# A change to a kernel

A Trainium2 kernel in raw Bass. Each change is traced through the code before it is run; then its result is given, and at the end why.

## The inputs

From the reference program:

~~~python
D_MODEL = 1024
BATCH = 1
SEQ = 256
DEPTH = 4
N_MIXERS = 3
N_FOX_LAYERS = (DEPTH + 2) // 3
N_HGRN_LAYERS = (DEPTH + 1) // 3
N_CONV_LAYERS = DEPTH // 3
FOX_HEADS = 16
FOX_HEAD_DIM = D_MODEL // FOX_HEADS
FOX_BLOCK = 128
FOX_IN_WIDTH = 3 * D_MODEL + FOX_HEADS
FORGET_BIAS_INIT = 1.0
HGRN_EXPAND = 128
HGRN_HEADS = D_MODEL // HGRN_EXPAND
HGRN_KEY_DIM = HGRN_EXPAND
HGRN_VAL_DIM = D_MODEL // HGRN_HEADS
HGRN_KEY_WIDTH = HGRN_HEADS * HGRN_KEY_DIM
HGRN_VAL_WIDTH = HGRN_HEADS * HGRN_VAL_DIM
HGRN_IN_WIDTH = 2 * HGRN_KEY_WIDTH + 2 * HGRN_VAL_WIDTH
HGRN_CHUNK = 64
CONV_WIDTH = 3
N_GROUPS = 4
EXPERTS_PER_GROUP = 8
N_EXPERTS = N_GROUPS * EXPERTS_PER_GROUP
TOP_K = 2
EXPERT_DIM = 256
DEEPNORM_ALPHA = (2 * DEPTH) ** 0.25
DEEPNORM_BETA = (8 * DEPTH) ** -0.25
LN_EPS = 1e-5
RMS_EPS = 1e-6
kernel_name = 'hybrid_fox_hgrn2_shortconv_hmoe_deepnorm'
_drawn_inputs = setup_inputs
def setup_inputs(seed: int = 0) -> dict:
    key = jax.random.key(seed)
    ks = jax.random.split(key, 22)
    d = D_MODEL
    return {
        'x': _normal(ks[0], (BATCH, SEQ, d), 1.0),
        'ln_mix_g': 1.0 + _normal(ks[1], (DEPTH, d), 0.02),
        'ln_mix_b': _normal(ks[2], (DEPTH, d), 0.02),
        'ln_ffn_g': 1.0 + _normal(ks[3], (DEPTH, d), 0.02),
        'ln_ffn_b': _normal(ks[4], (DEPTH, d), 0.02),
        'fox_w_in': _normal(ks[5], (N_FOX_LAYERS, d, FOX_IN_WIDTH), d ** -0.5),
        'fox_b_f': FORGET_BIAS_INIT + _normal(ks[6], (N_FOX_LAYERS, FOX_HEADS), 0.1),
        'fox_w_out': _normal(ks[7], (N_FOX_LAYERS, d, d), d ** -0.5 * DEEPNORM_BETA),
        'hgrn_w_in': _normal(ks[8], (N_HGRN_LAYERS, d, HGRN_IN_WIDTH), d ** -0.5),
        'hgrn_lb_logits': _normal(ks[9], (DEPTH, HGRN_KEY_WIDTH), 0.1),
        'hgrn_norm_g': 1.0 + _normal(ks[10], (N_HGRN_LAYERS, HGRN_VAL_DIM), 0.02),
        'hgrn_w_out': _normal(ks[11], (N_HGRN_LAYERS, HGRN_VAL_WIDTH, d), HGRN_VAL_WIDTH ** -0.5 * DEEPNORM_BETA),
        'conv_w_in': _normal(ks[12], (N_CONV_LAYERS, d, 3 * d), d ** -0.5),
        'conv_w': _normal(ks[13], (N_CONV_LAYERS, CONV_WIDTH, d), CONV_WIDTH ** -0.5),
        'conv_w_out': _normal(ks[14], (N_CONV_LAYERS, d, d), d ** -0.5 * DEEPNORM_BETA),
        'moe_w_group': _normal(ks[15], (DEPTH, d, N_GROUPS), d ** -0.5),
        'moe_b_group': _normal(ks[16], (DEPTH, N_GROUPS), 0.01),
        'moe_w_expert': _normal(ks[17], (DEPTH, d, N_EXPERTS), d ** -0.5),
        'moe_b_expert': _normal(ks[18], (DEPTH, N_EXPERTS), 0.01),
        'moe_w_gate': _normal(ks[19], (DEPTH, N_EXPERTS, d, EXPERT_DIM), d ** -0.5),
        'moe_w_up': _normal(ks[20], (DEPTH, N_EXPERTS, d, EXPERT_DIM), d ** -0.5),
        'moe_w_down': _normal(ks[21], (DEPTH, N_EXPERTS, EXPERT_DIM, d), EXPERT_DIM ** -0.5 * DEEPNORM_BETA),
    }
def setup_inputs(seed=0):
    import zlib
    import numpy as np
    out = dict(_drawn_inputs(seed))
    spreads = {}
    factors = {'fox_b_f': 3.877,
     'hgrn_lb_logits': 6.402,
     'hgrn_norm_g': 7.12,
     'moe_b_group': 8.0,
     'moe_b_expert': 8.0}
    for name, (base, spread) in spreads.items():
        noise = np.random.default_rng([zlib.crc32(name.encode()), seed]).standard_normal(out[name].shape)
        drawn = base * np.exp(spread * noise) if base else spread * noise
        out[name] = __import__('jax').numpy.asarray(drawn.astype(out[name].dtype))
    for name, factor in factors.items():
        out[name] = (out[name] * factor).astype(out[name].dtype)
    return out
~~~

## The kernel

This version passes the check below. Parts that the changes do not touch are left out, as marked.

~~~python
import math
from contextlib import ExitStack
import numpy as np
import concourse.bass as bass
from concourse import mybir
F32 = mybir.dt.float32
I32 = mybir.dt.int32
ACT = mybir.ActivationFunctionType
ALU = mybir.AluOpType
AX = mybir.AxisListType.X
P = 128
D = 1024
KD = D // P
T = 256
TC = T // P
DEPTH = 4
HEADS, HD = 16, 64
HH, HK = 8, 128
CW = 3
NG, EG = 4, 8
NE = NG * EG
ED = 256
FC = ED // P
HB = 512
NH = D // HB
# ... lines 26 to 28 left out
QE = 4
W = P // QE
NQ = NE // QE
NW = T // W
GU = 4
# ... lines 34 to 40 stand in the diff
MORE = (NW - 1) * NQ
FREE = 1
KINDS = [layer % 3 for layer in range(DEPTH)]
IN_UNITS = {0: 6, 1: 8, 2: 6}
WEIGHTS_FIRST = {0: range(4), 1: (2, 3), 2: range(6)}
HGRN_ORDER = [2, 3, 0, 1, 4, 5, 6, 7]
MIX_UNITS = {k: n + NH for k, n in IN_UNITS.items()}
MIX_AT = [sum(MIX_UNITS[KINDS[i]] + NQ * QU for i in range(l)) for l in range(DEPTH)]
MOE_AT = [MIX_AT[l] + MIX_UNITS[KINDS[l]] for l in range(DEPTH)]
PACKED = MOE_AT[-1] + NQ * QU
# ... lines 51 to 65 stand in the diff
    return at, nth
SLOT_OF, NTH = slot_plan()
LEVELS = [64, 32, 16, 8, 4, 2, 1]
NL = len(LEVELS) + 1
DIRECT = 3
NM = NL - DIRECT
def constants():
    i, j = np.arange(P)[:, None], np.arange(P)[None, :]
    parts = {
        "tri": i <= j, "ones": np.ones((P, P)), "strict": i < j,
        "alpha": np.eye(P) * ALPHA,
        "causal": np.concatenate([(j > i) * BIG, np.zeros((P, P)), (j > i) * BIG], 1),
        "iota": np.broadcast_to(np.arange(W) + 1, (P, W)),
        "eps": np.full((P, 1), LN_EPS),
        "rev": np.broadcast_to(EG - np.arange(EG), (P, EG)),
    }
    spans, masks = [], []
    for m in LEVELS:
        block_i, block_j = i // (2 * m), j // (2 * m)
        mid = block_j * 2 * m + m
        later = (j >= mid) & (i >= mid) & (i <= j)
# ... lines 87 to 103 stand in the diff
        self.of = {"A": 0, "V": 0}
        self.user, self.before = {}, {}
    def add(self, key, bank, drainer):
        self.no[key] = len(self.no) + 1
# ... lines 108 to 110 left out
        self.before[key] = self.user.get(bank)
        self.user[bank] = key
    def mark(self, name, banks):
        self.before[name] = [self.user[b] for b in banks if b in self.user]
# ... lines 115 to 188 left out
def build(nc, a, out):
    with ExitStack() as ctx:
        def sb(name, shape, dt=F32):
            return ctx.enter_context(nc.sbuf_tensor(name, shape, dt))
        def sem(name):
            return ctx.enter_context(nc.semaphore(name))
# ... lines 195 to 198 left out
        const = sb("const", [P, CONST.shape[1]])
        work = sb("work", [P, EARLY_AT + EARLY * UNIT])
        extra = work[:, O_AT + TC * D:]
        small = sb("small", [P, 512])
        w_router = sb("w_router", [P, KD, NG + NE])
        b_router = sb("b_router", [P, DEPTH, NG + NE])
        taps = sb("taps", [P, CW, KD])
        most = sb("most", [P, DEPTH], I32)
        psum = ctx.enter_context(nc.psum_tensor("psum", [P, 8, HB], F32))
        def table(name):
            return const[:, CONST_AT[name][0]:CONST_AT[name][1]]
# ... lines 210 to 217 stand in the diff
            if len(shape) == 1:
                return v
            names = "abcd"[:len(shape)]
            spec = f"p ({' '.join(names)}) -> p {' '.join(names)}"
            return v.rearrange(spec, **{k: s for k, s in zip(names[:-1], shape[:-1])})
        qa = region(work, 0, [HEADS, T])
        ka = region(work, 4096, [HEADS, T])
        v_sb = region(work, 8192, [TC, D])
        o_sb = region(work, O_AT, [TC, D])
        cum = region(work, O_AT, [2, T])
# ... lines 228 to 235 stand in the diff
        nmax = region(extra, 1952, [3, TC])
        rsum = region(extra, 1958, [2, TC])
        oT = region(work, 0, [KD, T])
        affine = region(work, EARLY_AT, [2, D])
        qT = region(work, 0, [HH, T])
        kT = region(work, 2048, [HH, T])
        fg = region(work, 4096, [TC, D])
        i_sb = region(work, 6144, [TC, D])
# ... lines 244 to 249 stand in the diff
        square = region(extra, 5888, [TC, P])
        norm_g = region(small, 384, [HK])
        ssq = region(small, 336, [TC, HH])
        ssq_t = region(small, 352, [TC, HH])
        rms = region(small, 368, [TC, HH])
        bT = region(work, 0, [KD, T])
# ... lines 256 to 268 stand in the diff
        lnv = region(small, 30, [TC])
        rstd = region(small, 32, [TC])
        nt = region(small, 34, [TC])
        nmr = region(small, 36, [TC])
        lg = region(small, 40, [TC, NG + NE])
# ... lines 274 to 285 left out
        w2 = region(small, 234, [TC])
        cmax = region(small, 236, [1])
        lb_in_sb = region(small, 240, [DEPTH, KD])
        lb_e = region(small, 272, [DEPTH, KD])
# ... lines 290 to 306 stand in the diff
        bank_filled = sem("bank_filled")
        drained_by = {"A": sem("drained_act"), "V": sem("drained_dve")}
        x_ready, z_ready = [sem(f"x_ready{c}") for c in range(TC)], sem("z_ready")
        nmr_ready, last_ready = sem("nmr_ready"), sem("last_ready")
        var_ready, seed_ready = sem("var_ready"), sem("seed_ready")
        ones_set = sem("ones_set")
        dve_step, act_step = sem("dve_step"), sem("act_step")
        lfz_ready, lfe_ready, lf_ready = sem("lfz_ready"), sem("lfe_ready"), sem("lf_ready")
        nmax_ready, p_ready = sem("nmax_ready"), sem("p_ready")
        fg_ready, log_ready = sem("fg_ready"), sem("log_ready")
        lbx_ready, lbe_ready, diag_ready = sem("lbx_ready"), sem("lbe_ready"), sem("diag_ready")
        sg_ready, qd_ready, kd_ready, sc_ready, ssq_ready, on_ready = (
            sem(n) for n in ("sg_ready", "qd_ready", "kd_ready", "sc_ready", "ssq_ready", "on_ready"))
        ssqe_ready, rms_seed = sem("ssqe_ready"), sem("rms_seed")
        pad_set, y_conv = sem("pad_set"), sem("y_conv")
        dge_ready, ege_ready, picked_ready, most_ready = (sem(n) for n in ("dge_ready", "ege_ready", "picked_ready", "most_ready"))
        cmax_ready = sem("cmax_ready")
        MOE = ("sel_ready", "gathered", "xw_ready", "silu_ready", "h_ready", "hT_filled", "hT_ready",
               "y0_ready", "y1_ready", "sel_made")
        first = {n: sem(f"{n}_1") for n in MOE}
        more = {n: sem(f"{n}_n") for n in MOE + ("combined", "shifted")}
        first["unit_used"], more["unit_used"] = unit_used, sem("unit_used_n")
        more_in = [sem(f"more_in{s}") for s in range(RING)]
        out_written = sem("out_written")
        def spare(sems):
            return FREE if sems is more else 0
        def filled(key):
            return bank_filled, FILLS.no[key]
        def drained(key):
# ... lines 336 to 343 left out
        def moe_used(l, v):
            return unit_used, NQ * QU * l + v + 1
# ... lines 346 to 361 left out
        def _(sp):
            def load(at, *unit):
                if unit == ("mix", 0, 0):
                    for s in range(PARTS):
                        cols = slice(s * UNIT // PARTS, (s + 1) * UNIT // PARTS)
                        sp.dma_start(slot(*unit)[:, cols], a["units"][at][:, cols]).then_inc(
                            part_in[s - 1] if s else unit_in[SLOT_OF[unit]], 16)
                elif unit[0] == "moe" and unit[2] == NQ * QU - 1:
                    for j in range(FC):
                        cols = slice(j * UNIT // FC, (j + 1) * UNIT // FC)
                        sp.dma_start(slot(*unit)[:, cols], a["units"][at][:, cols]).then_inc(
                            half_in if j else unit_in[SLOT_OF[unit]], 16)
                else:
                    sp.dma_start(slot(*unit), a["units"][at]).then_inc(unit_in[SLOT_OF[unit]], 16)
            def mixer(l):
                for m in range(MIX_UNITS[KINDS[l]]):
                    if m >= RING:
                        sp.wait_ge(*mix_used(l, m - RING))
                    elif l:
# ... lines 381 to 394 stand in the diff
                for v in range(NQ * QU):
                    if v < SLOTS:
                        slot_freed(l, v)
                    else:
                        sp.wait_ge(*moe_used(l, v - SLOTS))
                    load(MOE_AT[l] + v, "moe", l, v)
            def load_quad(l, q, u, to, into):
                sp.dma_start(to, a["units"][bass.ds(q * QU + (MOE_AT[l] + u), 1)].rearrange("n p c -> p (n c)")).then_inc(into, 16)
            def experts_more(l, runs):
                sp.wait_ge(unit_used, NQ * QU * (l + 1))
                with sp.Fori(0, NW - 1) as w:
                    with sp.Fori(0, NQ) as q:
# ... lines 407 to 414 stand in the diff
            for l in range(DEPTH):
                mixer(l)
                experts(l)
                runs = more_path(sp, l, runs, experts_more)
                sp.wait_ge(more["unit_used"], runs * (MORE * QU) + FREE)
            for c in range(TC):
                sp.wait_ge(last_ready, 2 * (c + 1))
                sp.dma_start(out[0, c * P:(c + 1) * P, :], x[:, c, :]).then_inc(out_written, 16)
            sp.wait_ge(out_written, 16 * TC)
        @block.gpsimd
        def _(pool):
# ... lines 426 to 433 left out
            def load_last_affine():
                l = DEPTH - 1
                pool.wait_ge(*moe_used(l, [v for v in range(NQ * QU) if SLOT_OF["moe", l, v] == RING][-1]))
                for g, name in enumerate(("ln_ffn_g", "ln_ffn_b")):
                    pool.dma_start(affine[:, g, :], a[name][l].partition_broadcast(P)).then_inc(last_in, 16)
            pool.dma_start(affine_t[:].rearrange("p j g k -> p (j g k)"), a["affine"]).then_inc(affine_in, 16)
            for l in range(DEPTH):
                kind, j = KINDS[l], KINDS[:l].count(KINDS[l])
                if kind == 0:
                    if l:
                        pool.wait_ge(x_ready[1], 4 * l - 2)
                    pool.dma_start(wf, a["fox_w_f"][j].rearrange("(k p) c -> p k c", p=P)).then_inc(wf_in, 16)
                    pool.dma_start(bf, a["fox_b_f"][j].partition_broadcast(P)).then_inc(wf_in, 16)
# ... lines 447 to 449 left out
                if l:
                    pool.wait_ge(*filled(("logits", l - 1)))
# ... lines 452 to 455 left out
                if kind == 0:
                    nc.gpsimd.memset(qa[64:66, :, :], 1.0).then_inc(ones_set, 1)
                    pool.wait_ge(*drained(("f", l)))
                    nc.gpsimd.memset(ka[64:66, :, :], 1.0).then_inc(ones_set, 1)
                    pool.wait_ge(ones_set, 2 * (j + 1))
                    pool.wait_ge(*drained(("cum", l)))
                    pool.dma_start(qa[65:66, :, :], cum[0:HEADS, 0:1, :]).then_inc(cum_in, 16)
                    pool.dma_start(ka[64:65, :, :], cum[0:HEADS, 1:2, :]).then_inc(cum_in, 16)
                elif kind == 1:
                    for h in range(HH):
                        pool.wait_ge(*drained(("E", l, h, TC - 1, 1)))
# ... lines 467 to 476 left out
        def _(pe):
            for s in (first["hT_filled"], more["hT_filled"], more["unit_used"], more["combined"]):
                pe.sem_inc(s, FREE)
            pe.wait_ge(const_in, 16)
            def free(key):
                before = FILLS.before[key]
                for b in before if isinstance(before, list) else [before] if before else []:
                    pe.wait_ge(*drained(b))
# ... lines 485 to 556 left out
            def attention(l, j):
# ... lines 558 to 572 left out
                pe.wait_ge(tables_in, 16)
# ... lines 574 to 579 left out
                pe.wait_ge(*drained(("q", l, 3)))
                pe.wait_ge(*drained(("k", l, 3)))
                pe.wait_ge(*drained(("v", l, 1, 1)))
                pe.wait_ge(cum_in, 32 * (j + 1))
                for h in range(HEADS + 3):
# ... lines 585 to 590 left out
                    if 2 <= h < HEADS + 2:
# ... lines 592 to 594 left out
                        pe.wait_ge(p_ready, j * HEADS + g + 1)
# ... lines 596 to 598 left out
                    if h >= 3:
# ... lines 600 to 602 left out
                        pe.wait_ge(*drained(("PT", l, g)))
# ... lines 604 to 608 left out
                o_transposes(l, lambda c: drained(("O", l, HEADS - 1)))
                free(("z banks", l))
                residual()
                pe.wait_ge(*drained(("oT", l, 1, 0)))
                pe.wait_ge(*drained(("oT", l, 1, 1)))
                output_projection(l, oT)
            def hgrn(l):
# ... lines 616 to 624 left out
                for c in range(TC):
                    for half in range(2):
                        pe.wait_ge(fg_ready, TC * half + c + 1)
                        transposes(("kT", l, c, half),
                                   [fg[:, c, (4 * half + i) * P:(4 * half + i + 1) * P] for i in range(4)])
                for m in range(2):
                    tokens_unit(l, 4 + m, "i", m)
                for m in range(2):
# ... lines 633 to 638 stand in the diff
                        for c in range(TC):
                            for b in range(2):
                                key = ("E", l, h, c, b)
                                free(key)
                                lfh = fg[:, c, h * P:(h + 1) * P]
                                if b == 0 or c == 0:
                                    last = nc.tensor.matmul(bank(key), lfh, spans[:, b * HB:(b + 1) * HB], start=True, stop=True)
                                else:
                                    nc.tensor.matmul(bank(key, 3 * P), lfh, spans[:, HB:HB + 3 * P], start=True, stop=True)
                                    last = nc.tensor.matmul(bank(key, P, 3 * P), lfh, tri, start=True, stop=True)
                                last.then_inc(bank_filled, 1)
                    if 1 <= h <= HH:
# ... lines 651 to 657 left out
                        for c in range(TC):
                            key = ("sc", l, g, c)
                            free(key)
                            for i in range(DIRECT, NL - 1):
                                kk = qk[:, g % 2, c, i, :]
                                nc.tensor.matmul(bank(key, P, (i - DIRECT) * P), kk, kk, start=True, stop=True)
                            for i, m in enumerate(LEVELS[:DIRECT]):
                                for b in range(P // (2 * m)):
                                    at = 2 * m * b
# ... lines 667 to 677 left out
                    if h >= 2:
# ... lines 679 to 681 left out
                        pe.wait_ge(*drained(("X", l, g)))
# ... lines 683 to 691 left out
                pe.wait_ge(*drained(("oT", l, 1, 0)))
                pe.wait_ge(*drained(("oT", l, 1, 1)))
# ... lines 694 to 702 left out
            def gather(sems, n, par, half, to=1):
                pe.wait_ge(sems["sel_made"], n + 1)
                if to == 1:
                    pe.wait_ge(sems["xw_ready"], n * 2 + (half + FREE))
# ... lines 707 to 712 left out
            def quad(sems, n, par, slots, ahead, last_quad):
                pe.wait_ge(sems["h_ready"], n + FREE)
                for u in range(GU):
# ... lines 716 to 720 left out
                    pe.wait_ge(*slots[u][1])
                    w = slots[u][0].rearrange("p (t e k f) -> p e k t f", t=2, e=QE, f=ED)
                    for kk in range(KD // GU):
                        k = u * (KD // GU) + kk
# ... lines 725 to 731 stand in the diff
                    gather(sems, n + 1, 1 - par, 0)
                pe.wait_ge(sems["h_ready"], n + (1 + FREE))
                pe.wait_ge(sems["y1_ready"], n + FREE)
                for i in range(FC):
                    nc.tensor.transpose(psum[:, 3, i * P:(i + 1) * P], h_sb[:, i * P:(i + 1) * P], ident)
                pe.wait_ge(sems["sel_ready"], n + 1)
                for c in range(TC):
                    last = nc.tensor.transpose(psum[:, 3, (FC + c) * P:(FC + c + 1) * P], selg[:, par, c, :], ident)
                last.then_inc(sems["hT_filled"], 1)
                if ahead:
                    gather(sems, n + 1, 1 - par, 1)
                pe.wait_ge(sems["hT_ready"], n + 1)
                pe.wait_ge(sems["y0_ready"], n + FREE)
                def down(h):
                    pe.wait_ge(*slots[GU + h][1])
                    w = slots[GU + h][0].rearrange("p (j e c) -> p e j c", e=QE, j=FC)
                    for j in range(FC):
                        if j and h == NH - 1 and last_quad and sems is first:
                            pe.wait_ge(half_in, 16 * (n // NQ + 1))
                        for e in range(QE):
                            rows = slice(W * e, W * (e + 1))
# ... lines 753 to 755 left out
                def combine(h):
                    pe.wait_ge(sems[("y0_ready", "y1_ready")[h]], n + (1 + FREE))
                    for c in range(TC):
                        last = nc.tensor.matmul(psum[:, 4 + NH * c + h, :], hT[:, FC + c, :], y_sb[:, h * HB:(h + 1) * HB],
                                                start=False, stop=last_quad, skip_group_check=True)
                        if last_quad and sems is first and h == NH - 1:
                            last.then_inc(z_ready, 1)
# ... lines 763 to 828 left out
        def _(act):
# ... lines 830 to 837 left out
            def scaled(j, k, dst, src):
                return nc.scalar.activation(dst, src, ACT.Identity, scale=affine_t[:, j, 0, k:k + 1], bias=affine_t[:, j, 1, k:k + 1])
            def x_drains(j):
                for half in range(2):
# ... lines 842 to 846 left out
                    for i in range(4):
                        ins = scaled(j, 4 * half + i, xT[:, 4 * half + i, 0:P], bank(key, P, i * P))
# ... lines 849 to 869 left out
            def attention(l, j):
# ... lines 871 to 876 left out
                for m in range(4):
                    key = ("q", l, m)
                    act.wait_ge(*filled(key))
                    for s in range(2):
                        ins = nc.scalar.activation(qa[0:HD, 4 * m + s:4 * m + s + 3:2, :],
                                                   psum[HD * s:HD * (s + 1), FILLS.bank[key], :].rearrange("p (m t) -> p m t", m=2),
                                                   ACT.Copy, scale=HD ** -0.5)
                    ins.then_inc(drained_by["A"], 1)
# ... lines 885 to 890 left out
                for h in range(HEADS + 2):
                    if h >= 2:
                        drain(("PT", l, h - 2), pT[:, h % 2, :], bank(("PT", l, h - 2), 3 * P))
                    if h < HEADS:
                        act.wait_ge(nmax_ready, j * HEADS + h + 1)
                        for c in range(TC):
                            cols = slice(0, P) if c == 0 else slice(P, 3 * P)
                            e = sm[:, h % 3, cols]
                            ins = nc.scalar.activation(e, e, ACT.Exp, scale=-1.0,
                                                       bias=nmax[:, h % 3, c:c + 1], accum_out=psums[:, h, c:c + 1])
                        ins.then_inc(p_ready, 1)
                o_drains(l)
            def hgrn(l):
# ... lines 904 to 907 left out
                for h in range(NH):
                    key, cols = ("lb", l, h), slice(h * HB, (h + 1) * HB)
                    act.wait_ge(*filled(key))
# ... lines 911 to 914 left out
                for c in range(TC):
                    for half in range(2):
                        key = ("kT", l, c, half)
                        drain(key, kT[:, 4 * half:4 * half + 4, c * P:(c + 1) * P],
# ... lines 919 to 926 left out
                for h in range(HH + 2):
# ... lines 928 to 935 left out
                    if h >= 2:
                        g = h - 2
                        act.wait_ge(*filled(("pv", l, g)))
                        act.wait_ge(ssq_ready, g)
                        for c in range(TC):
                            ins = nc.scalar.activation(square[:, c, :], bank(("pv", l, g), P, c * P), ACT.Square,
                                                       accum_out=ssq[:, c, g:g + 1])
                        ins.then_inc(ssq_ready, 1)
# ... lines 944 to 947 left out
                for name, to in (("b", bT), ("c", zT[:, :, CW - 1:PADT])):
                    for m in range(4):
                        drain((name, l, m), to[:, 2 * m:2 * m + 2, :], bank((name, l, m)).rearrange("p (m t) -> p m t", m=2))
# ... lines 951 to 957 stand in the diff
                nc.scalar.activation(silu_g, psum[:, 0, 0:ED], ACT.Silu).then_inc(sems["silu_ready"], 1)
                if ahead:
                    tokens(l, sems, n + 1, 1 - par, 0)
                    tokens(l, sems, n + 1, 1 - par, 1)
                act.wait_ge(sems["unit_used"], n * QU + (QU + spare(sems)))
                nc.scalar.activation(y_sb[:, HB:D], psum[:, 3, :], ACT.Copy).then_inc(sems["y1_ready"], 1)
            def experts(l):
                tokens(l, first, l * NQ, 0, 0)
                tokens(l, first, l * NQ, 0, 1, 2)
# ... lines 967 to 971 left out
            def experts_more(l, runs):
                with act.Fori(0, NW - 1) as w:
                    with act.Fori(0, NQ) as q:
                        n = runs * MORE + w * NQ + q
# ... lines 976 to 978 left out
            act.wait_ge(affine_in, 16)
            for sems in (first, more):
                act.sem_inc(sems["xw_ready"], FREE)
                act.sem_inc(sems["y1_ready"], FREE)
# ... lines 983 to 990 stand in the diff
                    attention(l, KINDS[:l].count(0))
                elif KINDS[l] == 1:
                    hgrn(l)
# ... lines 994 to 1006 left out
        def _(dve):
            v = nc.vector
            steps = [0]
            def step(ins):
                steps[0] += 1
                ins.then_inc(dve_step, 1)
# ... lines 1013 to 1015 left out
            def x_drains(j):
                for half in range(2):
                    key = ("xT", j, 1, half)
                    dve.wait_ge(*filled(key))
# ... lines 1020 to 1023 left out
                    for i in range(4):
                        k = 4 * half + i
                        ins = v.tensor_scalar(xT[:, k, P:T], bank(key, P, i * P), affine_t[:, j, 0, k:k + 1],
                                              affine_t[:, j, 1, k:k + 1], ALU.mult, ALU.add)
                    ins.then_inc(drained_by["V"], 1)
            def o_drains(l):
                for c in range(TC):
                    key = ("oT", l, c, 1)
                    dve.wait_ge(*filled(key))
# ... lines 1033 to 1039 left out
            def norm(j):
                z = [[psum[:, 4 + NH * c + h, :] for h in range(NH)] for c in range(TC)]
                def statistics(c):
                    dve.wait_ge(z_ready, TC * j + c + 1)
# ... lines 1044 to 1062 left out
                if j == 2 * DEPTH - 1:
                    dve.wait_ge(last_in, 32)
                    for c in range(TC):
                        statistics(c)
                        for h in range(NH):
                            ins = v.scalar_tensor_tensor(out=x[:, c, h * HB:(h + 1) * HB], in0=z[c][h], scalar=mv[:, c, 0:1],
# ... lines 1069 to 1089 left out
            def attention(l, j):
                key = ("f", l)
                dve.wait_ge(wf_in, 32 * (j + 1))
                dve.wait_ge(*filled(key))
                v.tensor_tensor(lf_z, bank(key, TC * HEADS).rearrange("p (c h) -> p c h", c=TC),
                                bf.unsqueeze(1).to_broadcast([P, TC, HEADS]), ALU.add).then_inc(drained_by["V"], 1)
                dve.wait_ge(*drained(key))
# ... lines 1097 to 1100 left out
                for m in range(4):
                    key = ("k", l, m)
                    dve.wait_ge(*filled(key))
                    for s in range(2):
                        ins = v.tensor_copy(ka[0:HD, 4 * m + s:4 * m + s + 3:2, :],
                                            psum[HD * s:HD * (s + 1), FILLS.bank[key], :].rearrange("p (m t) -> p m t", m=2))
                    ins.then_inc(drained_by["V"], 1)
                key = ("cum", l)
                dve.wait_ge(*filled(key))
                c16 = psum[0:HEADS, FILLS.bank[key], 0:T]
                v.tensor_copy(cum[0:HEADS, 0, :], c16)
                v.tensor_scalar(cum[0:HEADS, 1, :], c16, -1.0, None, ALU.mult).then_inc(drained_by["V"], 1)
                if l == 0:
                    lower_bounds()
                for h in range(HEADS + 3):
                    if h < HEADS:
                        key = ("S", l, h)
                        dve.wait_ge(*filled(key))
                        if h >= 3:
                            dve.wait_ge(*filled(("PT", l, h - 3)))
                        s = sm[:, h % 3, :]
                        v.tensor_tensor(s, causal, bank(key, 3 * P), ALU.subtract).then_inc(drained_by["V"], 1)
                        dve.wait_ge(*drained(key))
                        v.tensor_reduce(nmax[:, h % 3, 0:1], s[:, 0:P], AX, ALU.min)
                        v.tensor_reduce(nmax[:, h % 3, 1:2], s[:, P:3 * P], AX, ALU.min).then_inc(nmax_ready, 1)
                    if h >= 3:
                        g = h - 3
                        key = ("O", l, g)
                        dve.wait_ge(p_ready, j * HEADS + g + 1)
                        step(v.reciprocal(rsum[:, g % 2, :], psums[:, g, :]))
                        dve.wait_ge(*filled(key))
                        for c in range(TC):
                            ins = v.tensor_scalar(o_sb[:, c, g * HD:(g + 1) * HD], bank(key, HD, c * P + (g % 2) * HD),
                                                  rsum[:, g % 2, c:c + 1], None, ALU.mult)
                        ins.then_inc(drained_by["V"], 1)
# ... lines 1136 to 1147 left out
            def hgrn(l):
# ... lines 1149 to 1151 left out
                for h in range(NH):
                    for c in range(TC):
                        f, cols = fg[:, c, h * HB:(h + 1) * HB], slice(h * HB, (h + 1) * HB)
                        dve.wait_ge(*drained(("fg", l, h, c)))
                        dve.wait_ge(*drained(("lb", l, h)))
                        step(v.tensor_tensor(f, f, lbs[:, 1, cols], ALU.mult))
                        v.tensor_tensor(f, f, lbs[:, 0, cols], ALU.add).then_inc(fg_ready, 1)
                dve.wait_ge(norm_in, 16)
                for h in range(NH):
                    for c in range(TC):
                        g = sg_sb[:, c, h * HB:(h + 1) * HB].rearrange("p (h v) -> p h v", v=HK)
# ... lines 1163 to 1168 stand in the diff
                        for i, m in enumerate(LEVELS):
                            e = qk[:, h % 2, :, i, :].rearrange("p c (b s m) -> p c b s m", s=2, m=m)[:, :, :, 1, :]
                            q = qT[:, h, :].rearrange("p (c b s m) -> p c b s m", c=TC, s=2, m=m)[:, :, :, 1, :]
                            v.tensor_tensor(e, e, q, ALU.mult)
                        e = qk[:, h % 2, 1, NL - 1, :]
                        v.tensor_tensor(e, e, qT[:, h, P:T], ALU.mult).then_inc(qd_ready, 1)
                    if 1 <= h <= HH:
                        g = h - 1
                        for c in range(TC):
                            dve.wait_ge(sc_ready, TC * g + c)
                            key = ("sc", l, g, c)
                            dve.wait_ge(*filled(key))
# ... lines 1181 to 1183 left out
                            dve.wait_ge(*filled(("dg", l, g)))
                            ins = v.tensor_tensor(masked[:, NM - 1, :], bank(("dg", l, g), P, c * P), ident, ALU.mult)
                            if c == TC - 1:
                                ins.then_inc(drained_by["V"], 1)
                                dve.wait_ge(*drained(("dg", l, g)))
                            else:
                                step(ins)
                                dve.wait_ge(*drained(key))
                            v.tensor_reduce(scT[:, g % 2, c, :], masked.rearrange("p i t -> p t i"), AX,
                                            ALU.add).then_inc(sc_ready, 1)
                    if h >= 2:
                        g = h - 2
                        key = ("pv", l, g)
                        dve.wait_ge(*filled(key))
# ... lines 1198 to 1201 left out
                dve.wait_ge(*drained(key))
# ... lines 1203 to 1210 left out
            def convolution(l):
                dve.wait_ge(taps_in, 16 * CW)
                dve.wait_ge(pad_set, 1)
                for m in range(4):
                    key = ("h", l, m)
                    two = slice(2 * m, 2 * m + 2)
                    dve.wait_ge(*drained(("c", l, m)))
                    dve.wait_ge(*filled(key))
# ... lines 1219 to 1221 left out
                    dve.wait_ge(*drained(key))
                    for w in range(CW):
                        for k in (2 * m, 2 * m + 1):
                            z, tap = zT[:, k, w:w + T], taps[:, w, k:k + 1]
                            if w == 0:
                                ins = v.tensor_scalar(yT[:, k, :], z, tap, None, ALU.mult)
                            else:
                                ins = v.scalar_tensor_tensor(out=yT[:, k, :], in0=z, scalar=tap, in1=yT[:, k, :],
# ... lines 1230 to 1232 left out
            def first_best(*searches):
                for part in range(5):
                    for of, n, largest, at, ranks, onehot in searches:
                        if part == 0:
                            ins = v.tensor_reduce(largest, of, AX, ALU.max)
                        elif part == 1:
                            ins = v.tensor_tensor(ranks, of, over(largest, n), ALU.is_equal)
                        elif part == 2:
                            back = rev[:, 0:n].unsqueeze(1).unsqueeze(1).to_broadcast([P, TC, of.shape[2], n])
                            ins = v.tensor_tensor(ranks, ranks, back, ALU.mult)
                        elif part == 3:
                            ins = v.tensor_reduce(at, ranks, AX, ALU.max)
                        else:
                            ins = v.tensor_tensor(onehot, ranks, over(at, n), ALU.is_equal)
# ... lines 1247 to 1298 left out
            def quad(sems, n, ahead):
# ... lines 1300 to 1306 left out
                v.tensor_copy(y_sb[:, 0:HB], psum[:, 2, :]).then_inc(sems["y0_ready"], 1)
# ... lines 1308 to 1317 left out
            def experts_more(l, runs):
                dve.wait_ge(z_ready, TC * (2 * l + 2))
                with dve.Fori(0, NW - 1) as w:
                    v.tensor_scalar(rank, rank, float(-W), None, ALU.add).then_inc(more["shifted"], 1)
# ... lines 1322 to 1331 left out
            dve.wait_ge(affine_in, 16)
# ... lines 1333 to 1351 left out
def packed(inputs):
# ... lines 1353 to 1355 left out
    for l in range(DEPTH):
# ... lines 1357 to 1367 left out
        both = moe[:, :GU].reshape(NQ, GU, P, 2, QE, KD // GU, ED)
        for t, name in enumerate(("moe_w_gate", "moe_w_up")):
            both[:, :, :, t] = inputs[name][l].reshape(NQ, QE, GU, KD // GU, P, ED).transpose(0, 2, 4, 1, 3, 5)
        moe[:, :GU] = both.reshape(NQ, GU, P, UNIT)
        moe[:, GU:] = inputs["moe_w_down"][l].reshape(NQ, QE, FC, P, NH, HB).transpose(0, 4, 3, 2, 1, 5).reshape(NQ, NH, P, UNIT)
    return units
def packed_affine(inputs):
    rows = [[inputs[f"ln_{sub}_{name}"][l] for name in "gb"] for l in range(DEPTH) for sub in ("mix", "ffn")]
    return np.ascontiguousarray(np.asarray(rows, np.float32).reshape(2 * DEPTH, 2, KD, P).transpose(3, 0, 1, 2).reshape(P, -1))
# ... lines 1377 to 1385 stand in the diff
    aps = {n: nc.dram_tensor(f"in_{n}", v.shape, mybir.dt.from_np(v.dtype), kind="ExternalInput").ap() for n, v in arrays.items()}
    out = nc.dram_tensor("out", (1, T, D), F32, kind="ExternalOutput").ap()
    build(nc, aps, out)
    r = run_bass_kernel_spmd(nc, [{f"in_{n}": v for n, v in arrays.items()}], core_ids=[0])
    return r.results[0]["out"]
~~~

## The check

Each version is built for the chip and then run in the instruction-level simulator with its race detector on. The run must end, and the outputs must be finite and agree with the reference within bounds. A version can fail by a data race, a semaphore race, a deadlock, NaN or inf, wrong values, a read of memory that it has not written, or a refusal by the build. The simulator fills memory that was never written with NaN and refuses most reads of bytes that still belong to an earlier tile.

## Change 1, to the kernel above

~~~diff
--- before.py
+++ after.py
@@ -34,7 +34,7 @@
 QU = GU + FC
 UNIT = 4096
 RING = 6
-EARLY = 3
+EARLY = 5
 SLOTS = RING + EARLY
 PARTS = 4
 WINDOW_LIMIT = W
@@ -51,15 +51,17 @@
 def slot_plan():
     at, nth, held = {}, {}, [0] * SLOTS
     order = list(range(RING))
-    early = list(range(RING, SLOTS))
+    e0, e1, e2, e3, e4 = range(RING, SLOTS)
     def put(unit, slot):
         held[slot] += 1
         at[unit], nth[unit] = slot, held[slot]
     for l in range(DEPTH):
         for m in range(MIX_UNITS[KINDS[l]]):
             put(("mix", l, m), order[m % RING])
-        r = {0: [2, 3, 4, 5, "e", 0, 1], 1: [4, 5, 0, 1, "e", 2, 3], 2: ["e", 2, 3, 4, 5, 0, 1]}[KINDS[l]]
-        cycle = [s for k in r for s in ((early[-1:] + early[:-1] if KINDS[l] == 0 else early) if k == "e" else [order[k]])]
+        r = [order[k] for k in range(RING)]
+        cycle = {0: r[2:] + [e3, e4, e0, e2, e1] + r[:2],
+                 1: r[4:] + r[:2] + [e0, e1, e2, e3, e4] + r[2:4],
+                 2: [e1, e2, e3, e4] + r[2:] + [r[0], e0, r[1]]}[KINDS[l]]
         for v in range(NQ * QU):
             put(("moe", l, v), cycle[v % SLOTS])
         order = [s for s in (cycle * 2)[NQ * QU % SLOTS:][:SLOTS] if s < RING]
@@ -87,17 +89,17 @@
         earlier = (j < mid) & (i > j) & (i < mid)
         spans.append(later | earlier)
         masks.append((block_i == block_j) & (i < mid) & (j >= mid))
-    parts["spans"] = np.concatenate(spans + [i > j], 1)
-    parts["masks"] = np.concatenate([sum(masks[:DIRECT + 1])] + masks[DIRECT + 1:], 1)
     parts["ident"] = np.eye(P)
     at, n = {}, 0
     for name, a in parts.items():
         at[name] = (n, n + a.shape[1])
         n += a.shape[1]
-    return np.concatenate([np.asarray(a, np.float32) for a in parts.values()], 1), at
-CONST, CONST_AT = constants()
-EARLY_AT = 6160
-O_AT = EARLY_AT + UNIT
+    tables = np.concatenate(spans + [i > j] + [sum(masks[:DIRECT + 1])] + masks[DIRECT + 1:], 1).astype(np.float32)
+    return np.concatenate([np.asarray(a, np.float32) for a in parts.values()], 1), at, tables
+CONST, CONST_AT, TABLES = constants()
+EARLY_AT = 4688
+O_AT = 10240
+TABLES_AT = EARLY_AT + (EARLY - 1) * UNIT
 class Fills:
     def __init__(self):
         self.no, self.bank, self.drainer, self.count = {}, {}, {}, {}
@@ -210,8 +212,6 @@
         ident, ones, tri, strict = (table(n) for n in ("ident", "ones", "tri", "strict"))
         ln_eps = table("eps")
         alpha_i, causal, iota, rev = (table(n) for n in ("alpha", "causal", "iota", "rev"))
-        spans = table("spans")
-        masks = const[:, CONST_AT["masks"][0]:CONST_AT["ident"][1]]
         def region(t, at, shape):
             n = int(np.prod(shape))
             v = t[:, at:at + n]
@@ -228,8 +228,8 @@
         lf = region(work, O_AT + 512, [TC, HEADS])
         lf_t = region(work, O_AT + 544, [TC, HEADS])
         lf_z = region(work, O_AT + 576, [TC, HEADS])
-        wf = region(work, 5568, [KD, HEADS])
-        bf = region(work, 5696, [HEADS])
+        wf = region(work, 4544, [KD, HEADS])
+        bf = region(work, 4672, [HEADS])
         sm = region(extra, 0, [3, 384])
         pT = region(extra, 1152, [2, 384])
         psums = region(extra, 1920, [HEADS, TC])
@@ -244,6 +244,8 @@
         sg_sb = region(work, 8192, [TC, D])
         lbs = region(work, O_AT, [2, D])
         lb_diag = region(work, 6144, [KD, P])
+        tables = region(work, TABLES_AT, [TABLES.shape[1]])
+        spans, masks = tables[:, 0:NL * P], tables[:, NL * P:]
         qk = region(extra, 0, [2, TC, NL, P])
         masked = region(extra, 4096, [NM, P])
         scT = region(extra, 5120, [2, 3, P])
@@ -256,13 +258,13 @@
         PADT = T + CW - 1
         zT = region(work, 2048, [KD, PADT])
         yT = region(work, 2048 + KD * PADT, [KD, T])
-        xw = region(work, 0, [2, KD, P])
-        sel = region(work, 2048, [2, TC, P])
-        selg = region(work, 2560, [2, TC, P])
-        silu_g = region(work, 3072, [ED])
-        h_sb = region(work, 3328, [ED])
-        hT = region(work, 3584, [FC + TC, P])
-        y_sb = region(work, 4096, [D])
+        xw = region(work, 0, [KD, P])
+        sel = region(work, 1024, [2, TC, P])
+        selg = region(work, 1536, [2, TC, P])
+        silu_g = region(work, 2048, [ED])
+        h_sb = region(work, 2304, [ED])
+        hT = region(work, 2560, [FC + TC, P])
+        y_sb = region(work, 3072, [D])
         stats = region(small, 0, [TC, 2, 6])
         mv = region(small, 24, [TC, 2])
         ve = region(small, 28, [TC])
@@ -290,17 +292,17 @@
         lb_m = region(small, 304, [KD])
         lb_s = region(small, 312, [KD])
         lb_v = region(small, 320, [KD])
-        picked = region(work, 5120, [TC, NE])
-        gates = region(work, 5184, [TC, NE])
-        rank = region(work, 5248, [TC, NE])
-        a1 = region(work, 5312, [TC, NE])
-        a2 = region(work, 5376, [TC, NE])
-        le = region(work, 5440, [TC, NE])
-        ranks = region(work, 5504, [TC, NE])
+        picked = region(work, 4096, [TC, NE])
+        gates = region(work, 4160, [TC, NE])
+        rank = region(work, 4224, [TC, NE])
+        a1 = region(work, 4288, [TC, NE])
+        a2 = region(work, 4352, [TC, NE])
+        le = region(work, 4416, [TC, NE])
+        ranks = region(work, 4480, [TC, NE])
         const_in, b_in, w_r_in, wf_in, taps_in, lb_in, cum_in, norm_in = (
             sem(n) for n in ("const_in", "b_in", "w_r_in", "wf_in", "taps_in", "lb_in", "cum_in", "norm_in"))
         x_in = [sem(f"x_in{c}") for c in range(TC)]
-        affine_in, last_in, tables_in = sem("affine_in"), sem("last_in"), sem("tables_in")
+        affine_in, last_in, tables_in, spans_in = (sem(n) for n in ("affine_in", "last_in", "tables_in", "spans_in"))
         unit_in = [sem(f"unit_in{s}") for s in range(SLOTS)]
         part_in, half_in = [sem(f"part_in{s}") for s in range(1, PARTS)], sem("half_in")
         unit_used, half_ready = sem("unit_used"), sem("half_ready")
@@ -381,14 +383,19 @@
                         before = [v for v in range(NQ * QU) if SLOT_OF["moe", l - 1, v] == SLOT_OF["mix", l, m]][-1]
                         sp.wait_ge(*moe_used(l - 1, before))
                     load(MIX_AT[l] + m, "mix", l, m)
+                    if KINDS[l] == 1 and m == RING - 1:
+                        sp.wait_ge(*moe_used(l - 1, NQ * QU - 1))
+                        sp.dma_start(tables, a["tables"]).then_inc(spans_in, 16)
             def slot_freed(l, v):
                 s = SLOT_OF["moe", l, v]
                 if s < RING:
                     sp.wait_ge(*mix_used(l, [m for m in range(MIX_UNITS[KINDS[l]]) if SLOT_OF["mix", l, m] == s][-1]))
-                elif KINDS[l] == 1:
+                elif KINDS[l] == 1 or (KINDS[l] == 0 and s == RING + 1):
                     sp.wait_ge(*filled(("oT", l, TC - 1, 1)))
-                elif KINDS[l] == 0 and s < SLOTS - 1:
-                    sp.wait_ge(*filled(("O", l, HEADS - 1) if s == RING else ("oT", l, TC - 1, 1)))
+                elif KINDS[l] == 0 and s in (RING, RING + 2):
+                    sp.wait_ge(*(filled if s == RING else drained)(("O", l, HEADS - 1)))
+                elif KINDS[l] == 2 and s == RING:
+                    sp.wait_ge(z_ready, TC * (2 * l + 1))
                 elif l:
                     sp.wait_ge(*moe_used(l - 1, NQ * QU - 1))
             def experts(l):
@@ -407,8 +414,8 @@
                         sp.wait_ge(more["unit_used"], runs * (MORE * QU) + w * (NQ * QU) + q * QU + FREE)
                         for u in range(QU):
                             load_quad(l, q, u, ring[:, u, :], more_in[u])
-            tables = CONST_AT["ident"][0]
-            sp.dma_start(const[:, tables:], a["const"][:, tables:]).then_inc(const_in, 16)
+            first_const = CONST_AT["ident"][0]
+            sp.dma_start(const[:, first_const:], a["const"][:, first_const:]).then_inc(const_in, 16)
             for c in range(TC):
                 sp.dma_start(x[:, c, :], a["x"][0, c * P:(c + 1) * P, :]).then_inc(x_in[c], 16)
             runs = 0
@@ -633,6 +640,7 @@
                     tokens_unit(l, 6 + m, "g", m)
                 pe.wait_ge(*drained(("q", l, 3)))
                 pe.wait_ge(log_ready, 4)
+                pe.wait_ge(spans_in, 16)
                 pe.wait_ge(*drained(("i", l, 1, 1)))
                 for h in range(HH + 2):
                     if h < HH:
@@ -725,7 +733,7 @@
                         for e in range(QE):
                             rows = slice(W * e, W * (e + 1))
                             last = nc.tensor.matmul(psum[rows, 0, :].rearrange("p (t f) -> p t f", t=2),
-                                                    xw[:, par, k, rows], w[:, e, kk],
+                                                    xw[:, k, rows], w[:, e, kk],
                                                     start=(k == 0), stop=(k == KD - 1))
                     last.then_inc(sems["unit_used"], 1)
                 if ahead:
@@ -951,7 +959,7 @@
             def tokens(l, sems, n, par, half, at=1):
                 act.wait_ge(sems["gathered"], n * 2 + half + 1)
                 for i in range(4):
-                    ins = scaled(2 * l, 4 * half + i, xw[:, par, 4 * half + i, :], psum[:, at, i * P:(i + 1) * P])
+                    ins = scaled(2 * l, 4 * half + i, xw[:, 4 * half + i, :], psum[:, at, i * P:(i + 1) * P])
                 ins.then_inc(sems["xw_ready"], 1)
             def quad(l, sems, n, par, ahead):
                 act.wait_ge(sems["unit_used"], n * QU + (GU + spare(sems)))
@@ -983,8 +991,8 @@
             nc.scalar.preload_act_table_set("natural_log_exp_and_others")
             x_drains(-1)
             act.wait_ge(part_in[-1], 16)
-            tables = CONST_AT["ident"][0]
-            act.dma_start(const[:, 0:tables], a["const"][:, 0:tables]).then_inc(tables_in, 16)
+            first_const = CONST_AT["ident"][0]
+            act.dma_start(const[:, 0:first_const], a["const"][:, 0:first_const]).then_inc(tables_in, 16)
             runs = 0
             for l in range(DEPTH):
                 if KINDS[l] == 0:
@@ -1163,6 +1171,7 @@
                         dve.wait_ge(*drained(("g", l, h, c)))
                         v.tensor_tensor(g, g, norm_g.unsqueeze(1).to_broadcast([P, 4, HK]), ALU.mult).then_inc(sg_ready, 1)
                 dve.wait_ge(sg_ready, 4)
+                dve.wait_ge(spans_in, 16)
                 for h in range(HH + 2):
                     if h < HH:
                         dve.wait_ge(*drained(("E", l, h, TC - 1, 1)))
@@ -1377,9 +1386,10 @@
 def kernel(**inputs):
     import concourse.bacc as bacc
     from concourse.bass_utils import run_bass_kernel_spmd
-    nc = bacc.Bacc("TRN2", target_bir_lowering=False, num_devices=1)
+    nc = bacc.Bacc("TRN2", target_bir_lowering=False, num_devices=1, dynamic_dma_scratch_size=4096)
     arrays = {n: np.ascontiguousarray(inputs[n]) for n in INS}
     arrays["const"] = CONST
+    arrays["tables"] = TABLES
     arrays["affine"] = packed_affine(inputs)
     arrays["units"] = packed({n: np.asarray(v) for n, v in inputs.items()})
     arrays["fox_w_f"] = np.ascontiguousarray(np.asarray(inputs["fox_w_in"])[:, :, 3 * D:])
~~~

### Trace

1. The hunks, in order.
   - `EARLY = 5`, so SLOTS = 11.
   - `slot_plan` names e0..e4 (slots 6..10) with a new cycle per kind.
   - Spans and masks leave `const` for a DRAM array `tables`. EARLY_AT = 4688, O_AT = 10240, TABLES_AT = 21072.
   - `wf`/`bf` move to 4544/4672.
   - `spans`/`masks` become slices of work.
   - `xw` loses its double buffer, and the MoE scratch packs into 0..4544.
   - New semaphore `spans_in`. A tables DMA goes on the sync queue after mixer unit 5.
   - `slot_freed` gets new cases. `tables` locals are renamed.
   - PE and DVE wait on `spans_in`. `dynamic_dma_scratch_size=4096`.

2. Layout. Early slots: e0 4688..8784, e1 8784..12880, e2 12880..16976, e3 16976..21072, e4 21072..25168. `work` is 4688+5·4096 = 25168. `extra` starts at 10240+2048 = 12288. MoE scratch: xw 0..1024, sel ..1536, selg ..2048, silu_g ..2304, h_sb ..2560, hT ..3072, y_sb ..4096, seven [2,32] regions ..4544, wf ..4672, bf ..4688. Nothing overlaps, and e0 starts exactly where bf ends.

3. Space, in bytes per partition. const: 4·128+384+32+1+8+128 = 1065 floats, 4260 B. work: 100672 B. The printed small tensors: 2048+1152+576+96+16 = 3888. Declarations at 195-198 are left out; from use they are x (8192), xT (8192), ring (98304) and affine_t (512). Total 224020. Limit: 229376−4096, about 225,200. About 1.2 KB remains, so it fits with modest padding.

4. Does the smaller scratch starve a gpsimd DMA? The Trainium skill's DMA page puts the tx and rx rings on 16 partitions each, with 16 B descriptors: 16·4096/16 = 4096 per ring. wf makes 128·8 = 1024 runs, and bf and the affine rows far fewer. Some pool loads are left out; the printed ones fit.

5. Table contents. `spans + [i > j]` is 8·128 = 1024 = NL·P. The masks are one sum plus masks[4:7], 4·128 = 512. Formerly `masks` also took in ident. Is that missed? The sc bank holds i = 3..6, four blocks of 128, and the diagonal block is printed as `masked[:, NM - 1, :]` times `ident` directly. Four masks are what the printed arithmetic needs; the multiply at 1181-1183 is left out.

6. Tables DMA into e4 (21072..22608). It follows `sp.wait_ge(*moe_used(l - 1, NQ * QU - 1))` in layer 1, so e4's reads in layer 0 are over. HGRN scratch ends with square at 12288+6144 = 18432, below it. Both readers wait `spans_in, 16`: PE before the E loop, DVE before its loop. Only layer 1 is kind 1, so 16 is right. Sync waits there on units issued before, so no cycle forms. Unit loads into e4 in layer 1 wait `filled(("oT", l, TC - 1, 1))`, which follows every mask product through scT, pv and the output.

7. slot_plan. 48 mod 11 = 4. Kind 0: cycle [2,3,4,5,e3,e4,e0,e2,e1,0,1]; the tail from index 4 gives ring order 0,1,2,3,4,5. Layer 1: [4,5,0,1,e0..e4,2,3] gives 2,3,4,5,0,1. Layer 2: [e1..e4,4,5,0,1,2,e0,3]; units 44..47 land in e1..e4 and the order becomes 4,5,0,1,2,3. The cycle length equals SLOTS, so `moe_used(l, v - SLOTS)` names the same slot. Unit 47 in e4 is still split by columns, with `half_in` intact.

8. Fox slots. e0 covers ka (4096..8192) and v_sb up to 8784. Its wait is filled O of head 15; S and O matmuls precede that on PE, which the skill's tensor page says completes matmuls in program order. e2 covers sm from 12880, pT, psums, nmax and rsum (to 14250). Is filled O enough for rsum? The code uses `drained` there, and DVE's increment is on the scaling that reads rsum. e1 covers the rest of v_sb, o_sb and sm's start, and waits the last oT fill, after o_sb is read. e3 and e4 lie above 14250, and for layer 3 wait the previous MoE.

9. Conv. yT is 4112..6160, now inside e0. `sp.wait_ge(z_ready, TC * (2 * l + 1))` is 10 for l = 2. Norm j = 4 waits up to 2·4+2 = 10, so this is both tokens' completion of the output projection, the last reader of yT. It sits at v = 9, and mixer units 6 and 7 were issued earlier, so the wait ends. e1..e4 wait layer 1's last unit.

10. New aliases into the next layer. fg (4096..6144) now meets e0; ACT writes it only after a layer-1 PE fill, behind all layer-0 expert matmuls. y_sb (3072..4096) now lies in qa, whose rows 64:66 gpsimd memsets early, and under zT's pad at 3854. Could that overtake the last combine? The earlier layout had hT at 3584..4096 in both places, and combine reads hT and y_sb in the same matmul, so whatever held that memset back until hT was read covers y_sb too. The exact wait is left out.

11. wf for layer 3 waits x_ready[1] ≥ 10, after the layer-2 mixer; 4544..4688 is above ranks, below e0, and yT has been consumed by then. Within attention, ka overlaps it, but DVE writes ka after `filled(("f", l))` and after reading bf, and the gpsimd memset of ka waits drained f.

12. Single xw. Could ACT write quad n+1 tokens while PE reads quad n? `act.wait_ge(sems["unit_used"], n * QU + (GU + spare(sems)))` waits for all four gate/up units, then silu, then tokens. In the first quad, 4. In quad 7, 42+4 = 46. Across the first and more paths, `tokens` waits `gathered`, and that gather is on PE behind the older xw matmuls. This closes.

13. The last affine load uses EARLY_AT..+2048, wholly within e0, and waits the last unit with slot RING. Matching.

14. No fault is found. The riskiest new access is the overwrite of the single xw by ACT, closed by the `unit_used` wait in `quad`; the next is yT under e0, closed by the `z_ready` wait. Residual doubt rests on left-out lines (mask multiply, slot addressing) and the 1.2 KB margin. The forecast is a pass.

Verdict before the run: it passes the check (chance of passing: 82 in 100).

### Result

The version passed the check. It also gave the right result on a Trainium2 chip.

## Why change 1 passed

A near version failed with a data race:

~~~text
RaceCondition: Single-core race (core 0)
WRITE(work) without proper synchronization with prior op READ(work) which is DVE instruction #113, but this WRITE is only synchronized with DVE instructions through #105. The current op is SDMA packets on HWDGE queue of SP (qSPDynamicHW) engines 0,1,2,3,4,5,6,7,8,9,10,11,12,13,14,15 (#21 on engine 0).
[cut]
~~~

From that version to this one:

~~~diff
--- before.py
+++ after.py
@@ -394,5 +394,5 @@
                     sp.wait_ge(*filled(("oT", l, TC - 1, 1)))
                 elif KINDS[l] == 0 and s in (RING, RING + 2):
-                    sp.wait_ge(*filled(("O", l, HEADS - 1)))
+                    sp.wait_ge(*(filled if s == RING else drained)(("O", l, HEADS - 1)))
                 elif KINDS[l] == 2 and s == RING:
                     sp.wait_ge(z_ready, TC * (2 * l + 1))
~~~

The fragile place is early slot e2. It starts at 12880, and `psums` and `rsum` lie inside it (14208 to 14250). Attention's last head reads both on DVE: `v.reciprocal(rsum[:, g % 2, :], psums[:, g, :])`, then two scalings by `rsum[:, g % 2, c:c + 1]`.

The O matmul's fill says that PE wrote the bank, not that DVE has drained it. DVE itself waits `dve.wait_ge(*filled(key))` before the scalings, so these reads can come after the fill. The line `(filled if s == RING else drained)(("O", l, HEADS - 1))` makes e2 wait for `ins.then_inc(drained_by["V"], 1)` on the last scaling. For e0 the fill is enough: it overlays `ka` and part of `v_sb`, read there only by PE.

The near version used `filled` for both slots. Its message names an SP DMA write of `work` against a DVE read, ordered through #105 but not #113. The pair is not named; likely it is an expert unit's load into e2 against head 14's first scaling, which reads `rsum`.

The rule, from the code and the message: a load from another engine's queue must wait on an increment that shows the last read by a compute engine complete, either the reader's own or one from an engine that waited for it. In the kernel before the change, `rsum` lay at 14262 to 14266, inside a slot that waited for the last `oT` fill, which follows the O drain. The near version on a chip: not run.

The trace in hindsight. The forecast was right. Step 8 decided it: it asked "Is filled O enough for rsum?" and closed the question with `drained`, the very word the near version lacked. Steps 8 and 9 are loose: e0 starts at 4688, so it holds only the later parts of `ka` (4096 to 8192) and of `yT` (4112 to 6160), not all of either. The sums recount: 224020 B against about 225,200 B, 48 mod 11 = 4, z_ready 10, 42+4 = 46. Step 10 rested on a left-out wait, and it named only the pad at 3854, while the pads at 3080, 3338 and 3596 also fall in `y_sb`. Steps 3 to 5 leaned on left-out declarations, pool loads and mask lines. The pass settles the space margin and, for the simulator, these orderings on the paths that ran; the chip run shows a right result only.

To carry over. When a change overlays a weight-load slot on scratch, list every engine that reads any of that scratch, small statistics included, and check that the load's wait follows the last read of each; a PSUM fill says nothing of the engine that drains it beyond what the filling engine had waited for.
